# A change to a kernel

A Trainium2 kernel in raw Bass. Each change is traced through the code before it is run; then its result is given, and at the end why.

## The inputs

From the reference program:

~~~python
D_MODEL = 1024
BATCH = 1
SEQ = 512
DEPTH = 1
CHUNK = 64
Q_BLOCK = 128
NORM_EPS = 1e-6
MASK_VALUE = -1e30
TINY = 1e-30
MIX_WIDTH = D_MODEL
HGRN_HEADS = 4
HGRN_WIDTH = MIX_WIDTH // 4
HGRN_KEY_DIM = HGRN_WIDTH // HGRN_HEADS
HGRN_VAL_DIM = HGRN_WIDTH // HGRN_HEADS
POOL_WINDOWS = (2, 4, 8, 16)
POOL_GROUPS = len(POOL_WINDOWS)
POOL_WIDTH = MIX_WIDTH // 4
POOL_GROUP_DIM = POOL_WIDTH // POOL_GROUPS
FOX_HEADS = 8
FOX_WIDTH = MIX_WIDTH // 2
FOX_HEAD_DIM = FOX_WIDTH // FOX_HEADS
IN_WIDTHS = (HGRN_WIDTH, HGRN_WIDTH, HGRN_WIDTH, HGRN_WIDTH,
             POOL_WIDTH, POOL_WIDTH,
             FOX_WIDTH, FOX_WIDTH, FOX_WIDTH, FOX_WIDTH, FOX_HEADS)
IN_WIDTH = int(sum(IN_WIDTHS))
IN_SPLIT_POINTS = tuple(int(v) for v in np.cumsum(IN_WIDTHS)[:-1])
N_HEADS_A = 8
N_KV_A = 2
HEAD_DIM_A = 64
WINDOW = 128
BLOCK = 128
N_HEADS_B = 8
QK_NOPE = 64
QK_ROPE = 32
V_DIM_B = 64
Q_LORA = 256
KV_LORA = 128
ROPE_THETA = 10000.0
D_FF = 4 * D_MODEL
EPS = 1e-6
def setup_inputs(seed=0):
    out = dict(first_inputs(seed))
    for name, value in second_inputs(seed + 1).items():
        if name != "x":
            out[name + "_2"] = value
    return out
def setup_inputs(seed=0):
    import zlib
    import numpy as np
    out = dict(_drawn_inputs(seed))
    spreads = {}
    factors = {'pre_norm_mix_2': 3.064,
     'q_a_norm_2': 8.0,
     'kv_a_norm_2': 6.265,
     'post_norm_mix_2': 12.704,
     'pre_norm_mlp_2': 44.714,
     'post_norm_mlp_2': 64.474,
     'sinks_2': 8.0}
    for name, (base, spread) in spreads.items():
        noise = np.random.default_rng([zlib.crc32(name.encode()), seed]).standard_normal(out[name].shape)
        drawn = base * np.exp(spread * noise) if base else spread * noise
        out[name] = __import__('jax').numpy.asarray(drawn.astype(out[name].dtype))
    for name, factor in factors.items():
        out[name] = (out[name] * factor).astype(out[name].dtype)
    return out
~~~

## The kernel

This version passes the check below. Parts that the changes do not touch are left out, as marked.

~~~python
from contextlib import ExitStack
import numpy as np
import concourse.bass as bass
from concourse import mybir
F32 = mybir.dt.float32
F32R = mybir.dt.float32r
I32 = mybir.dt.int32
U8 = mybir.dt.uint8
ALU = mybir.AluOpType
ACT = mybir.ActivationFunctionType
AX = mybir.AxisListType
T = 512
# ... lines 13 to 15 left out
BIG = 3.0e38
# ... lines 17 to 28 left out
P_LB, P_HG, P_PS, P_QA, P_KV, P_FB, P_SINK = 48, 50, 52, 54, 56, 57, 58
NPAR = 66
C_ID, C_TRI, C_BLK, C_PERM, C_BAND, C_RST, C_COR, C_PW, C_FREQ, C_EPS, C_ONE, C_SEL, C_QS, C_KRM = (
# ... lines 32 to 57 left out
    return s
PLAN = stream_plan()
# ... lines 60 to 67 stand in the diff
    for quarter in range(4):
        t = at // 2 if at < 24 else 12 + (at - 24) * 7 // 8
        FILL1.setdefault(t, []).append((c, quarter))
        END1[c] = t
        at += 1
SILU1 = (("q", 0), ("gc", 0), ("gc", 1), ("q", 1), ("gc", 2), ("pb", 0), ("pb", 1), ("gc", 3), ("ga", 0), ("ga", 1))
SILU1_OF = {"q": ("w1e", 2, 1), "gc": ("w1c", 1, 0), "pb": ("w1e", 2, 5), "ga": ("w1e", 1, 8)}
SILU1_AT = [END1[CH[SILU1_OF[s][0], SILU1_OF[s][1] * p + SILU1_OF[s][2]]] + 1 for s, p in SILU1]
# ... lines 76 to 88 stand in the diff
del at, c, quarter, part, t
SIGNALS = {
    "gemm": "gemm", "score": "score", "turned": "tr", "weighted": "pv", "levels": "hl", "recurrence": "sg kp ho hs",
    "rows": "pm rot vp", "statistics": "ss sp sw",
    "weights_high": "hi", "exponent": "exp snk", "softmax_copied_act": "pta", "gate_steps": "ga1 ga2 ga3 fa fc le",
# ... lines 94 to 100 stand in the diff
    "residual": "yn xn yy yr xs", "latent": "cq kr qa cn ka va kn", "rotation": "rqs rks rx ro", "gated": "ma mb",
    "decayed": "u1 u2 qe ut", "window": "pa", "sum": "xa ya ca", "zero": "zero", "merged": "mg", "positions": "di",
    "rotated_kept": "ks qp",
}
SIGNAL_OF = {event: name for name, events in SIGNALS.items() for event in events.split()}
class Tally:
    def __init__(self, semaphore):
        self.semaphore, self.count, self.value, self.known = semaphore, {}, {}, False
    def up(self, *event):
        name = SIGNAL_OF[event[0]]
        n = self.count[name] = self.count.get(name, 0) + 1
        assert self.known or event not in self.value, event
        self.value[event] = n
        return self.semaphore(name), 1
    def to(self, *event):
        assert event in self.value or not self.known, event
        return self.semaphore(SIGNAL_OF[event[0]]), self.value.get(event, 1)
class Count:
# ... lines 119 to 122 left out
    reciprocal = memset = dma_start = wait_ge = then_inc = preload_act_table_set = op
def build(nc, A, out):
    with ExitStack() as ctx:
        def sb(name, shape, dt=F32):
# ... lines 127 to 138 left out
        par = sb("par", [128, NPAR])
        sm = sb("sm", [128, 64])
        ones = sb("ones", [128, 128])
        sel = sb("sel", [128, 8], F32R)
        WN = sb("WN", [128, 256])
        R, acc = sb("R", [128, T]), sb("acc", [128, T])
        S = [sb(f"S{i}", [128, T]) for i in range(4)]
        PT = [sb(f"PT{i}", [128, 4, 128]) for i in range(2)]
        MK = sb("MK", [128, T])
        tmp = [sb(f"tmp{i}", [128, T]) for i in range(4)]
        AR = sb("AR", [128, 28 * T])
        UP2, NCS = sb("UP2", [128, 528]), sb("NCS", [128, T], F32R)
# ... lines 151 to 153 left out
        ident = con[:, C_ID:C_ID + 128]
# ... lines 155 to 161 left out
        lbx, nsink, rcol, rv = sm[:, 12:16], sm[:, 48:56], sm[:, 56:60], sm[:, 60:64]
        def pcol(c, n=1):
            return par[:, c:c + n]
# ... lines 165 to 169 left out
        def col(k):
            return slice(128 * k, 128 * k + 128)
        def rows(b):
            return slice(64 * b, 64 * b + 64)
        VC = ar(0, 2048, 4, 512)
        QC = [ar(2048 + 1024 * i, 1024, 2, 512) for i in range(2)]
# ... lines 176 to 186 left out
        ND = ar(9216, 1024, 4, 256)
# ... lines 188 to 195 left out
        QA = ar(4096, 2048, 4, 512)
        KA = ar(6144, 512)
        VA = ar(7168, 512, 4, 128)
        CQ = ar(7680, 1536, 3, 512)
        QK = [ar(0, 2048, 4, 512), ar(4096, 2048, 4, 512)]
        VB = ar(2048, 2048, 4, 512)
# ... lines 202 to 217 left out
        up, to = tally.up, tally.to
        seat, lease = {}, {}
        def tenant(i, *back):
            before, lease[i] = lease.get(i), back
            seat[back] = PB[i]
            return PB[i], before
# ... lines 224 to 227 left out
        def quarter(k):
            return slice(32 * (k % 4), 32 * (k % 4) + 32)
        def landed(c):
# ... lines 231 to 246 stand in the diff
                3: (tmp[0][:], rcol, tmp[2][:], 1.0 / 256), 4: (tmp[3][:], rcol, S[0][:], 1.0 / 128)}
        SQX = [S[k][:] if k < 4 else ar(12288 + 512 * (k - 4), 512) for k in range(8)]
# ... lines 249 to 251 left out
        half_of = [slice(256 * x, 256 * x + 256) for x in range(2)]
# ... lines 253 to 263 left out
        def pe(e):
# ... lines 265 to 287 left out
            def four(name, banks, backs, xa, xb, high, low, order):
                got = [tenant(i, *back) for i, back in zip(banks, backs)]
                for n in range(4):
# ... lines 291 to 293 left out
                    for kk in range(2):
                        k = order[2 * n + kk]
                        first, last = n == kk == 0, n == 3 and kk == 1
# ... lines 297 to 322 left out
            def four_by_halves(name, banks, backs, s):
                got = [tenant(i, *back) for i, back in zip(banks, backs)]
                for n, x in ((0, 0), (1, 0), (2, 0), (0, 1), (1, 1), (2, 1), (3, 0), (3, 1)):
# ... lines 326 to 329 left out
                    for kk in range(2):
                        k = 2 * n + kk
                        first, last = n == kk == x == 0, n == 3 and kk == x == 1
# ... lines 333 to 410 left out
            spread(0, 6)
# ... lines 412 to 477 stand in the diff
                lhs, rhs = (UR[lv % 4], UR[lv % 4]) if m else (KH, QH)
# ... lines 479 to 552 left out
            for p in range(4):
                released[CH["w1c", p]] = ("sz", "gc", p)
                for w in range(2):
                    released[CH["w1q", 2 * p + w]] = ("qk", p, w)
            turns, bank = 0, None
# ... lines 558 to 566 stand in the diff
                    if 3 <= d < 11:
# ... lines 568 to 579 left out
                for c, q in FILL1.get(t, ()):
# ... lines 581 to 608 left out
                        e.wait_ge(*to(*before))
# ... lines 610 to 616 stand in the diff
            narrow(CH["w2r", 0], *tenant(1, "kr"))
            tile(CH["w2e", 0], *tenant(4, "qa", 1), hh, hl)
# ... lines 619 to 621 left out
            bank, before = tenant(6, "qa", 2)
# ... lines 623 to 651 left out
            def parted(m, second):
# ... lines 653 to 657 left out
                for k in range(4 * second, 4 * second + 4):
                    if m == 0:
                        e.wait_ge(*(to("ol", k - 4) if second else to("sl", k)))
# ... lines 661 to 665 left out
            turns = 0
# ... lines 667 to 680 stand in the diff
                    e.wait_ge(*to("va"))
                    for m in range(4):
                        i = e.transpose(values[:, col(m)], S[2][:, col(m)], ident)
                    i.then_inc(*up("vp"))
# ... lines 685 to 691 left out
                for c, q in FILL2.get(t, ()):
                    name, j, _ = PLAN[c]
# ... lines 694 to 797 left out
        def act(e):
# ... lines 799 to 809 left out
                    e.wait_ge(semaphore("par"), 16)
# ... lines 811 to 895 left out
            e.dma_start(par[:], A["par"]).then_inc(semaphore("par"), 16)
# ... lines 897 to 913 left out
            e.activation(lbx[:, 0:2], lbx[:, 0:2], ACT.Exp).then_inc(*up("le"))
# ... lines 915 to 917 left out
            e.activation(sel[:], con[:, C_SEL:C_SEL + 8], ACT.Copy).then_inc(*up("tri", 0))
            e.wait_ge(*to("zero", 7))
            e.activation(MK[:, T - 128:T], tri, ACT.Copy).then_inc(*up("tri"))
# ... lines 921 to 924 left out
            for m in range(4):
                e.activation(VC[:, m, :], seat["vc", m][:], ACT.Copy, scale=rtok[:, m:m + 1]).then_inc(*up("vc", m))
# ... lines 927 to 932 left out
            e.activation(e8, e8, ACT.Exp, scale=-1.0).then_inc(*up("fa", 1))
            e.wait_ge(*to("fa", 1))
            e.activation(e8, e8, ACT.Ln, bias=one[0:8]).then_inc(*up("fa", 2))
# ... lines 936 to 938 left out
            e.wait_ge(*to("nc"))
# ... lines 940 to 956 stand in the diff
                e.activation(PT[0][:, 0:w // 128, :], seat["pta", a, n][:, 0:w].rearrange("p (j s) -> p j s", s=128),
                             ACT.Copy).then_inc(*up("pta", a, n))
            for t in range(BEATS1):
                n, beat = divmod(t, 4)
                for p in range(2):
                    d = t - REC[p]
                    for lv in range(7):
                        if d == (lv if lv > 1 else 0):
                            m = LEVELS[lv]
                            U = UR[lv % 4].rearrange("p (n r) -> p n r", r=2 * m)
# ... lines 967 to 975 stand in the diff
                        hi(c + 2)
                for p in range(2):
                    d = t - END1[CH["w1e", 2 * p]]
                    z, x = ZG
                    if d == 2:
# ... lines 981 to 983 left out
                        e.activation(x, x, ACT.Exp, scale=-1.0).then_inc(*up("ga1", p, 1))
                        e.wait_ge(*to("ga1", p, 1))
                        e.activation(x, x, ACT.Ln, bias=one).then_inc(*up("ga1", p, 2))
                    if d == 4:
                        e.wait_ge(*to("gb", p, 0))
                        e.activation(BH, BH, ACT.Exp).then_inc(*up("ga2", p, 0))
                        e.wait_ge(*to("gb", p, 1))
                        e.activation(KH, x, ACT.Exp, scale=-1.0).then_inc(*up("ga2", p, 1))
                    if d == 6:
                        e.wait_ge(*to("gc", p, 0))
                        e.activation(z, z, ACT.Ln).then_inc(*up("ga3", p, 0))
                        e.wait_ge(*to("gc", p, 1))
                        e.activation(x, x, ACT.Ln, scale=float(2.0 ** 40)).then_inc(*up("ga3", p, 1))
                    if t == END1[CH["w1i", p]] + 1:
                        e.wait_ge(*(to("gemm", "ia") if p == 0 else to("gemm", CH["w1i", 1])))
                        for m in (2 * p, 2 * p + 1):
                            o = seat["ia", 2 * p + 1][:, 256 * (m % 2):256 * (m % 2) + 256]
                            e.activation(IA[:, m, :], o, ACT.Copy, scale=rtok[:, m:m + 1]).then_inc(*up("ia", m))
                    d = t - REC[p]
                    if d == 9:
                        e.wait_ge(*to("ux", p))
                        e.activation(UR[1], UR[1], ACT.Exp).then_inc(*up("uy", p))
                    if d == 10:
                        e.wait_ge(*to("bh", p))
                        e.activation(QE, BH, ACT.Exp).then_inc(*up("qx", p))
                        e.activation(eb, BH[:, 127:T:128], ACT.Exp).then_inc(*up("eb", p))
# ... lines 1010 to 1036 left out
                for p in range(4):
                    if t == FOX[p] + 1:
                        e.wait_ge(*to("fo", p))
# ... lines 1040 to 1046 left out
            e.activation(CS, S[0][:], ACT.Sin, scale=0.5).then_inc(*up("cs0"))
# ... lines 1048 to 1072 left out
            high("ch", CQ[:, 2, :], gh, 6, 2)
            hi(CH["w2g", 9])
# ... lines 1075 to 1083 stand in the diff
                        hi(c + 2)
                if t == 2:
                    e.wait_ge(*to("vp"))
                    e.activation(VA[:, :, :], seat["vt",][:].rearrange("p (m s) -> p m s", m=4),
                                 ACT.Copy).then_inc(*up("vt"))
                for j in range(16):
                    if t == END2[CH["w2g", j]] + 2:
# ... lines 1091 to 1100 left out
                for c, q in FILL2.get(t - 1, ()):
                    if PLAN[c][0] == "wvb":
                        e.wait_ge(*to("gemm", "vb" if q == 0 else c))
                        for m in (2 * q, 2 * q + 1):
                            e.activation(VB[:, m, :], seat["vb", m][:], ACT.Copy).then_inc(*up("vb", m))
                for p in range(4):
                    if t == END2[CH["wqk", p]] + 1:
# ... lines 1108 to 1125 stand in the diff
            for m in range(8):
                hi(CH["woab", m] + 2)
# ... lines 1128 to 1191 left out
        def dve(e):
# ... lines 1193 to 1204 left out
                e.tensor_tensor(low_, raw_of(c), high.bitcast(F32), ALU.subtract).then_inc(*up("lo", c))
# ... lines 1206 to 1225 left out
            def newton(name, v, x, *which):
# ... lines 1227 to 1230 left out
                e.scalar_tensor_tensor(x, v, 1.5, x, ALU.add, ALU.mult).then_inc(*up(name, *which))
            def root(s):
                _, cols, _, scale = STAT[s]
                e.wait_ge(*to("ss", s))
                e.tensor_scalar(rv, seat["sv", s][:, 0:4], scale, EPS, ALU.mult, ALU.add).then_inc(*up("sv", s))
# ... lines 1236 to 1238 left out
                e.tensor_tensor(DG.rearrange("p (c s) -> p c s", c=4),
                                ident.unsqueeze(1).to_broadcast([128, 4, 128]),
                                cols.unsqueeze(2).to_broadcast([128, 4, 128]), ALU.mult).then_inc(*up("dg", s))
# ... lines 1242 to 1244 left out
            def residual_half(s, k, x):
# ... lines 1246 to 1251 left out
                e.tensor_tensor(X[:, k, t], X[:, k, t], Y[:, k, t], ALU.add).then_inc(*up("xn", s, k, x))
# ... lines 1253 to 1265 left out
                lo(c + 13)
# ... lines 1267 to 1294 stand in the diff
                    e.wait_ge(*to("exp", a, n, 1))
# ... lines 1296 to 1305 stand in the diff
                e.tensor_copy(PT[1][:, 0:w // 128, :],
                              seat["ptd", a, n][:, 0:w].rearrange("p (j s) -> p j s", s=128)).then_inc(*up("ptd", a, n))
# ... lines 1308 to 1321 left out
            e.wait_ge(semaphore("par"), 16)
            e.tensor_tensor(lbx[:, 0:2], pcol(P_LB, 2), pcol(P_LB, 2), ALU.subtract).then_inc(*up("lb", 0))
            e.wait_ge(*to("le"))
            e.reciprocal(lbx[:, 2:4], lbx[:, 0:2]).then_inc(*up("lb", 1))
# ... lines 1326 to 1330 left out
            e.tensor_scalar(oml, nlb, -1.0, 1.0, ALU.mult, ALU.add).then_inc(*up("lb", 4))
# ... lines 1332 to 1366 left out
                e.tensor_tensor(NCS[r + 32:r + 40, :], NC, NCS[0:8, :].bitcast(F32), ALU.subtract).then_inc(*up("nl", b))
            e.wait_ge(*to("tri"))
            for t in range(BEATS1):
                n, beat = divmod(t, 4)
                for p in range(2):
# ... lines 1372 to 1393 left out
                    for lv in range(7):
                        if d == (lv if lv > 1 else 0):
                            m = LEVELS[lv]
                            n_ = T // (2 * m)
# ... lines 1398 to 1401 left out
                            if p and lv == 1:
# ... lines 1403 to 1416 stand in the diff
                        c = CH["w1q", 2 * p + w]
                        if t == END1[c] + 1:
                            e.wait_ge(*to("gemm", c))
                            if p > 1:
                                e.wait_ge(*to("score", 1, 4 * p - 5, 1))
                            e.scalar_tensor_tensor(QC[p % 2][:, w, :], seat["qk", p, w][:], (0.125, 1.0)[w], R[:],
                                                   ALU.mult, ALU.mult).then_inc(*up("qk", p, w))
                for k, ((s, p), start) in enumerate(zip(SILU1, SILU1_AT)):
                    z, o = ZS[k % 2], silu_out(s, p)
                    if t == start:
                        name, by, first = SILU1_OF[s]
                        e.wait_ge(*to("gemm", CH[name, by * p + first]))
# ... lines 1429 to 1432 left out
                        e.tensor_scalar(o, z, ZMIN, None, ALU.max).then_inc(*up("sm", s, p))
# ... lines 1434 to 1436 left out
                for p in range(2):
# ... lines 1438 to 1442 left out
                    if d == 3:
# ... lines 1444 to 1447 left out
                        e.scalar_tensor_tensor(x, z, 0.0, x, ALU.max, ALU.add).then_inc(*up("gb", p, 1))
# ... lines 1449 to 1453 left out
                        e.tensor_scalar(z, BH, CUT, None, ALU.max).then_inc(*up("gc", p, 0))
                        e.wait_ge(*to("ga2", p, 1))
                        e.tensor_scalar(x, BH, TINY, CUT, ALU.max, ALU.min).then_inc(*up("gc", p, 1))
# ... lines 1457 to 1534 left out
                        e.tensor_tensor(OG, seat["fo", p][:], GC[p % 2], ALU.mult).then_inc(*up("fo", p))
# ... lines 1536 to 1591 left out
            def queries(p):
                e.wait_ge(*to("gemm", CH["w2e", p - 1] if p else CH["w2k", 3]))
                e.scalar_tensor_tensor(QA[:, p, :], seat["qa", p][:], con[:, C_QS + p:C_QS + p + 1], R[:],
                                       ALU.mult, ALU.mult).then_inc(*up("qa", p))
            def latent(g):
# ... lines 1597 to 1601 left out
            def rotated(x, dst, scale, t1, *which):
# ... lines 1603 to 1605 left out
                e.scalar_tensor_tensor(x, x, scale, CS, ALU.mult, ALU.mult).then_inc(*up("rx", *which))
                e.wait_ge(*to("rx", *which))
                e.tensor_tensor(dst, x, t1[:], ALU.add).then_inc(*up("ro", *which))
# ... lines 1609 to 1623 left out
            e.tensor_tensor(KA, seat["ka",][:], R[:], ALU.mult).then_inc(*up("ka"))
            row(4)
            e.wait_ge(*to("rw", 4))
            latent(2)
            e.wait_ge(*to("gemm", CH["w2e", 4]))
            e.tensor_tensor(S[2][:], seat["va",][:], R[:], ALU.mult).then_inc(*up("va"))
# ... lines 1630 to 1636 stand in the diff
                if t == 7:
                    e.wait_ge(*to("rot", "rk"))
                    e.wait_ge(*to("sn"))
                    bank, r = seat["rks",], slice(64, 96)
                    e.tensor_tensor(tmp[3][r, :], bank[0:32, :], SN[0:32, :], ALU.mult).then_inc(*up("rx", "rk", 0))
                    e.tensor_tensor(KR[r, :], bank[r, :], CS[r, :], ALU.mult).then_inc(*up("rks"))
# ... lines 1643 to 1651 stand in the diff
                        lo(c + 2)
                for j in range(16):
# ... lines 1654 to 1660 stand in the diff
                        e.scalar_tensor_tensor(o, seat["gv", j][:], 0.5, R[:], ALU.mult, ALU.mult).then_inc(
                            *up("gv", j))
                for m in range(2):
                    if t == END2[CH["wqr", 0]] + 4 + m:
                        rotated(QR[:, m, :], QR[:, m, :], SC96, tmp[m], "rq", m)
                for p in range(4):
                    if t == END2[CH["wqk", p]] + 1:
# ... lines 1668 to 1682 stand in the diff
                c = CH["woab", m]
# ... lines 1684 to 1686 left out
                e.scalar_tensor_tensor(MG[:, m, :], SG_A[:, m, :], 1.0, seat["ma", m][:], ALU.add, ALU.mult).then_inc(
                    *up("ma", m))
                e.wait_ge(*to("gt", m))
                e.scalar_tensor_tensor(GB[:, m, :], GB[:, m, :], 1.0, seat["mb", m][:], ALU.add, ALU.mult).then_inc(
# ... lines 1691 to 1754 left out
        def pool(e):
# ... lines 1756 to 1781 left out
            for t in range(BEATS1):
                for p in range(2):
# ... lines 1784 to 1803 left out
                    if t == END1[CH["w1e", 4 + 2 * p]] + 1:
# ... lines 1805 to 1808 left out
                        for lv in range(2 if p == 0 else 4):
# ... lines 1810 to 1812 left out
                            e.tensor_tensor(dst[:, 2 * w - 1:528], cur[:, 2 * w - 1:528], cur[:, w - 1:528 - w],
                                            ALU.add).then_inc(*up("pa", p, lv))
# ... lines 1815 to 1817 left out
            e.dma_start(PIi[:, 0:T], A["pos"].to_broadcast([128, T])).then_inc(semaphore("po0"), 16)
# ... lines 1819 to 1831 left out
            e.tensor_tensor(tmp[0][:], tmp[0][:], tmp[1][:], ALU.add).then_inc(*up("ca"))
            def shared_key(s):
                for b in range(2):
                    e.tensor_copy(QK[s][64:96, 2 + b, :], KR[64:96, :]).then_inc(*up("ks", s, b))
            def rotated_queries(p):
                e.wait_ge(*to("ro", "rq", 1))
                for b in range(2):
                    h = 2 * p + b
                    g = h % 4
                    e.tensor_copy(QK[p % 2][64:96, b, :], QR[32 * g:32 * g + 32, h // 4, :]).then_inc(*up("qp", p, b))
# ... lines 1842 to 1852 stand in the diff
                e.wait_ge(*to("mb", m))
                e.tensor_tensor(MG[:, m, :], MG[:, m, :], GB[:, m, :], ALU.add).then_inc(*up("mg", m))
# ... lines 1855 to 1858 left out
            for m in (4, 5, 6):
                e.wait_ge(*to("yq", 3, m, 0))
                e.wait_ge(*(to("ya", 3, m - 1, 0) if m > 4 else to("ya", 3, 3)))
                e.tensor_tensor(acc[:, t], acc[:, t], tmp[m % 4][:, t], ALU.add).then_inc(*up("ya", 3, m, 0))
        def sync(e):
# ... lines 1864 to 1867 left out
            def load(c):
                name, j, _ = PLAN[c]
# ... lines 1870 to 1899 left out
        for program, _ in engines:
# ... lines 1901 to 1904 left out
        for program, engine in engines:
# ... lines 1906 to 1958 left out
def layout(inp):
    f = {n: np.asarray(v) for n, v in inp.items()}
# ... lines 1961 to 1966 stand in the diff
    a["w1i"] = w[:, 512:768].reshape(2, 4, 128, 256).transpose(0, 2, 1, 3).reshape(2, 128, 1024)
    a["w1e"] = tiles_e(np.concatenate([w[:, o:o + 128] for o in (256, 0, 384, 128, 1024, 1280, 1152, 1408, 768, 896)], 1))
    a["w1c"] = tiles_e(w[:, 3072:3584])
    o = f["w_out"][0]
# ... lines 1971 to 1977 stand in the diff
    a["w2e"] = tiles_e(np.concatenate([qa[:, 128:512], v[:, 2560:2816]], 1))
# ... lines 1979 to 1997 left out
    par = np.zeros((128, NPAR), np.float32)
    def put(c, vec):
        par[:, c:c + vec.size // 128] = vec.reshape(-1, 128).T
    for c, n in ((P_PRE1, "pre_norm_g"), (P_POST1, "post_norm_g"), (P_PREM, "pre_norm_mix_2"),
                 (P_POSTM, "post_norm_mix_2"), (P_PREF, "pre_norm_mlp_2"), (P_POSTF, "post_norm_mlp_2"),
                 (P_LB, "lower_bounds"), (P_HG, "hgrn_norm_g"), (P_PS, "pool_scale"), (P_QA, "q_a_norm_2"),
# ... lines 2004 to 2010 stand in the diff
    a["posc"] = f["positions_2"].reshape(4, 128).T
    return a
def kernel(**inputs):
# ... lines 2014 to 2017 left out
    for name, a in layout(inputs).items():
# ... lines 2019 to 2025 left out
~~~

## The check

Each version is built for the chip and then run in the instruction-level simulator with its race detector on. The run must end, and the outputs must be finite and agree with the reference within bounds. A version can fail by a data race, a semaphore race, a deadlock, NaN or inf, wrong values, a read of memory that it has not written, or a refusal by the build. The simulator fills memory that was never written with NaN and refuses most reads of bytes that still belong to an earlier tile.

## Change 1, to the kernel above

~~~diff
--- before.py
+++ after.py
@@ -60,8 +60,15 @@
 CH = {(name, j): c for c, (name, j, _) in enumerate(PLAN)}
 FAR_AT = CH["dne", 0]
 NARROW = {"w1f": P_PRE1, "w2r": P_PREM}
-STEPS = 16
-BEATS1 = 4 * STEPS + 16
+WIN = 8
+STEP = {1: [(p, (i,)) for p in range(4) for i in range(4)],
+        2: [(p, (2 * g, 2 * g + 1)) for p in range(4) for g in range(2)]
+        + [(p, i) for p in range(4) for i in ((0, 1), (2,), (3,))]}
+STEPS = {a: len(s) for a, s in STEP.items()}
+DONE = {(kind, p): max(n for n, s in enumerate(STEP[1 if kind == "fox" else 2]) if s[0] == p
+                       and (kind == "fox" or (n < WIN) == (kind == "window")))
+        for kind in ("fox", "window", "latent") for p in range(4)}
+BEATS1 = 4 * STEPS[1] + 16
 FILL1, END1 = {}, {}
 at = 0
 for c in range(CH["w1e", 0], CH["w1e", 9] + 1):
@@ -76,13 +83,13 @@
 SILU1_END = {s: t + 2 for s, t in zip(SILU1, SILU1_AT)}
 REC = [max(END1[CH["w1e", 2 * p]] + 7, SILU1_END["q", p]) + 1 for p in range(2)]
 POOLED = [END1[CH["w1e", 4 + 2 * p]] + 6 + 2 * p for p in range(2)]
-FOX = [max(16 * p + 20, SILU1_END["gc", p]) for p in range(4)]
+FOX = [max(4 * DONE["fox", p] + 8, SILU1_END["gc", p]) for p in range(4)]
 FILL2, END2 = {}, {}
-BEATS2 = 8 * STEPS + 8
+BEATS2 = 4 * STEPS[2] + 8
 at = 0
 for c in range(CH["w2g", 8], CH["w2g", 7] + 1):
     for part in range({"w2g": 4, "wqr": 2, "wvb": 2, "wqk": 1}[PLAN[c][0]]):
-        t = at * 69 // 38 if at < 38 else 70 + (at - 38) * 60 // 34
+        t = at * 81 // 72
         FILL2.setdefault(t, []).append((c, part))
         END2[c] = t
         at += 1
@@ -94,7 +101,7 @@
     "sigmoid": "sa gt", "decay": "ue qx uy eb hn nh", "features_high": "mh gmh ch oh sh xh uh",
     "mixed_kept": "ia oc oq pw vc", "latent_kept": "vt qr vb qn mo", "angle_act": "sn cs0 da", "ready_act": "tri",
     "squares": "xq cs2 c2 yq", "projection_kept": "yc y0 re", "root_act": "sl0 se wl we",
-    "weights_low": "lo", "maximum": "max", "reciprocal": "rc sus", "softmax": "norm", "softmax_copied_dve": "ptd",
+    "weights_low": "lo", "maximum": "max", "reciprocal": "rc sus snd", "softmax": "norm", "softmax_copied_dve": "ptd",
     "silu": "sz sm silu gv", "gate": "gz gb gf gc gs bh kh", "forget": "fz fb fs nc nl qk lb one", "span": "ud ux lv",
     "state": "kt st", "head_norm": "hv hr hg go", "window_mean": "pu wc wp po", "fox_out": "fo",
     "root": "sv rt n1 n2 dg rw r2", "features_low": "xl ml gml cl ol sl ul u2m", "angle": "ap an cs1 cos nd nk",
@@ -231,16 +238,32 @@
             if c < FAR_AT:
                 return semaphore(f"raw{c % NR}"), 16 * (c // NR + 1)
             return semaphore(f"far{(c - FAR_AT) % FAR}"), 16 * ((c - FAR_AT) // FAR + 1)
+        def windowed(a, n):
+            return a == 2 and n < WIN
         def step(a, n):
-            p, i = divmod(n % STEPS, 4)
-            lo = max(0, i - 1) if a == 2 and n < STEPS else 0
-            return p, i, lo, 128 * (i + 1 - lo)
+            p, blocks = STEP[a][n]
+            spans, at = [], 0
+            for i in blocks:
+                lo = max(0, i - 1) if windowed(a, n) else 0
+                spans.append((i, lo, at, 128 * (i + 1 - lo)))
+                at += spans[-1][3]
+            return p, spans
+        def width(a, n):
+            return sum(s[3] for s in step(a, n)[1])
+        def tiles_of(a, n):
+            spans = step(a, n)[1]
+            keys = {j: [s for s in spans if s[1] <= j <= s[0]] for j in range(spans[0][1], spans[-1][0] + 1)}
+            return sorted(keys.items(), key=lambda x: -len(x[1]))
         def head(a, n, b):
-            p = step(a, n)[0]
-            return p + 4 * b if a == 2 and n < STEPS else 2 * p + b
-        def scalars(n, b):
-            at = (2 * n + b) % 8
-            return [sm[:, 16 + 8 * x + at:17 + 8 * x + at] for x in range(4)]
+            p = STEP[a][n][0]
+            return p + 4 * b if windowed(a, n) else 2 * p + b
+        def event(name, a, n, b, x):
+            return (name, a, n, b) if x == len(STEP[a][n][1]) - 1 else (name, a, n, b, x)
+        def scalars(n, b, x=0, count=1):
+            at = 4 * (n % 2) + 2 * x + b
+            return [sm[:, 16 + 8 * y + at:16 + 8 * y + at + count] for y in range(4)]
+        def turn_beat(n):
+            return 1 if WIN <= n < STEPS[2] else 0
         def soft(n, b):
             return S[2 * (n % 2) + b]
         STAT = {0: (acc[:], rtok, R[:], 1.0 / D), 1: (acc[:], rtok, R[:], 1.0 / D), 2: (acc[:], rtok, R[:], 1.0 / D),
@@ -412,66 +435,79 @@
             tile(CH["w1q", 0], *tenant(7, "qk", 0, 0), hh, hl)
             tile(CH["w1q", 1], *tenant(5, "qk", 0, 1), hh, hl)
             def scores(a, n):
-                p, i, lo, w = step(a, n)
+                p, spans = step(a, n)
+                latent = a == 2 and not windowed(a, n)
                 bank = []
                 for b in range(2):
                     score, before = tenant(b, "max", a, n, b)
                     e.wait_ge(*to(*before))
                     bank.append(score)
-                first = n % 4 == 0
-                if a == 1:
-                    if first:
+                if spans[0][0] == 0:
+                    if a == 1:
                         e.wait_ge(*to("qk", p, 1))
-                    if n == 0:
-                        e.wait_ge(*to("nl", 1))
-                    for b in range(2):
-                        r = rows(b)
-                        e.matmul(bank[b][:, 0:w], sel[r, 2 * p + b:2 * p + b + 1].to_broadcast([64, 128]), NCS[r, 0:w],
-                                 start=True, stop=False)
-                    query = [QC[p % 2][rows(b), 0, col(i)] for b in range(2)]
-                    key = [QC[p % 2][rows(b), 1, 0:w] for b in range(2)]
-                elif n < STEPS:
-                    if first:
-                        e.wait_ge(*to("qa", p))
-                    if n == 0:
-                        e.wait_ge(*to("ka"))
-                    query = [QA[rows(b), p, col(i)] for b in range(2)]
-                    key = [KA[rows(b), 128 * lo:128 * i + 128] for b in range(2)]
-                else:
-                    if first:
+                        if n == 0:
+                            e.wait_ge(*to("nl", 1))
+                    elif latent:
                         e.wait_ge(*to("qn", p, 1))
                         e.wait_ge(*to("kn", p, 1))
                         e.wait_ge(*to("qp", p, 1))
-                    query = [QK[p % 2][0:96, b, col(i)] for b in range(2)]
-                    key = [QK[p % 2][0:96, 2 + b, 0:w] for b in range(2)]
-                parts = 2 if w > 256 and not (a == 2 and n >= STEPS) else 1
-                for x in range(parts):
-                    k = slice(w // parts * x, w // parts * (x + 1))
-                    for b in range(2):
-                        last = e.matmul(bank[b][:, k], query[b], key[b][:, k], start=a == 2, stop=x == parts - 1)
-                        if x == parts - 1:
-                            last.then_inc(*up("score", a, n, b))
+                    else:
+                        e.wait_ge(*to("qa", p))
+                        if n == 0:
+                            e.wait_ge(*to("ka"))
+                for y, (i, lo, at, w) in enumerate(spans):
+                    if a == 1:
+                        for b in range(2):
+                            r = rows(b)
+                            e.matmul(bank[b][:, at:at + w], sel[r, 2 * p + b:2 * p + b + 1].to_broadcast([64, 128]),
+                                     NCS[r, 0:w], start=True, stop=False)
+                        query = [QC[p % 2][rows(b), 0, col(i)] for b in range(2)]
+                        key = [QC[p % 2][rows(b), 1, 0:w] for b in range(2)]
+                    elif latent:
+                        query = [QK[p % 2][0:96, b, col(i)] for b in range(2)]
+                        key = [QK[p % 2][0:96, 2 + b, 0:w] for b in range(2)]
+                    else:
+                        query = [QA[rows(b), p, col(i)] for b in range(2)]
+                        key = [KA[rows(b), 128 * lo:128 * i + 128] for b in range(2)]
+                    parts = 2 if w > 256 and not latent else 1
+                    for x in range(parts):
+                        k0, k1 = w // parts * x, w // parts * (x + 1)
+                        for b in range(2):
+                            last = e.matmul(bank[b][:, at + k0:at + k1], query[b], key[b][:, k0:k1], start=a == 2,
+                                            stop=x == parts - 1)
+                            if x == parts - 1 and y == len(spans) - 1:
+                                last.then_inc(*up("score", a, n, b))
             def turn(a, n):
                 for b in range(2):
                     bank, before = tenant(b if a == 1 else 6 + b, ("pta", "ptd")[b], a, n)
                     e.wait_ge(*to(*before))
                     e.wait_ge(*to("norm", a, n, b))
-                    for j in range(step(a, n)[3] // 128):
-                        i = e.transpose(bank[:, col(j)], soft(n, b)[:, col(j)], ident)
+                    m = 0
+                    for j, spans in tiles_of(a, n):
+                        for _, lo, at, _ in spans:
+                            k = at + 128 * (j - lo)
+                            i = e.transpose(bank[:, col(m)], soft(n, b)[:, k:k + 128], ident)
+                            m += 1
                     i.then_inc(*up("tr", a, n, b))
             def weighted(a, n):
-                p, i, lo, _ = step(a, n)
-                if n % 4 == 0:
-                    before = tenant(3, *(("fo", p) if a == 1 else ("sl", p) if n < STEPS else ("mo", p)))[1]
+                p, spans = step(a, n)
+                window = windowed(a, n)
+                if spans[0][0] == 0:
+                    before = tenant(3, *(("fo", p) if a == 1 else ("sl", p) if window else ("mo", p)))[1]
                     e.wait_ge(*to(*before))
                 bank = PB[3]
                 e.wait_ge(*to("pta", a, n))
                 e.wait_ge(*to("ptd", a, n))
-                for j in range(lo, i + 1):
+                m, tiles = 0, tiles_of(a, n)
+                for y, (j, spans) in enumerate(tiles):
+                    c = len(spans)
+                    i = spans[0][0]
                     for b in range(2):
                         h = 2 * p + b
-                        v = VC[:, j, rows(h)] if a == 1 else VA[:, j, rows(b)] if n < STEPS else VB[:, j, rows(h)]
-                        x = e.matmul(bank[rows(b), col(i)], v, PT[b][:, j - lo, :], start=j == lo, stop=j == i)
+                        v = VC[:, j, rows(h)] if a == 1 else VA[:, j, rows(b)] if window else VB[:, j, rows(h)]
+                        soft_t = PT[b][:, m:m + c, :].rearrange("p j s -> p (j s)")
+                        x = e.matmul(bank[rows(b), 128 * i:128 * (i + c)], v, soft_t, start=y == 0, stop=y == len(tiles) - 1)
+                    m += c
                 x.then_inc(*up("pv", a, n))
             def level(p, lv):
                 m = LEVELS[lv]
@@ -558,9 +594,9 @@
             for t in range(BEATS1):
                 n, beat = divmod(t, 4)
                 if beat == 0:
-                    if 1 < n <= STEPS + 1:
+                    if 1 < n <= STEPS[1] + 1:
                         weighted(1, n - 2)
-                    if 0 < n < STEPS:
+                    if 0 < n < STEPS[1]:
                         scores(1, n)
                 for p in range(2):
                     d = t - REC[p]
@@ -610,7 +646,7 @@
                     some(c, 2 * q, 2, bank, hh, hl)
                 if t == 1:
                     scores(1, 0)
-                if beat == 1 and 0 < n <= STEPS:
+                if beat == 1 and 0 < n <= STEPS[1]:
                     turn(1, n - 1)
             project(1, "o1", gh, gl, "mh", "ml", ORDER1)
             four_by_halves("w2k", (7, 2, 3, 0), [("cq", 0), ("cq", 1), ("cq", 2), ("qa", 0)], 1)
@@ -667,14 +703,14 @@
             for t in range(BEATS2):
                 n, beat = divmod(t, 4)
                 if beat == 0:
-                    if n == 2 * STEPS + 1:
+                    if n == STEPS[2] + 1:
                         parted(0, 0)
-                    if 1 < n <= 2 * STEPS + 1:
+                    if 1 < n <= STEPS[2] + 1:
                         weighted(2, n - 2)
-                    if n < 2 * STEPS:
+                    if n < STEPS[2]:
                         scores(2, n)
-                    if 0 < n <= 2 * STEPS:
-                        turn(2, n - 1)
+                if beat == turn_beat(n) and 0 < n <= STEPS[2]:
+                    turn(2, n - 1)
                 if t == 1:
                     values, before = tenant(7, "vt")
                     e.wait_ge(*to(*before))
@@ -940,17 +976,20 @@
             for b in range(2):
                 e.activation(NCS[64 * b:64 * b + 8, :], NC, ACT.Copy).then_inc(*up("nh", b))
             def exponents(a, n):
-                w = step(a, n)[3]
-                for b in range(2):
-                    nm, su, _, ex = scalars(n, b)
-                    s = soft(n, b)[:, 0:w]
-                    e.wait_ge(*to("max", a, n, b))
-                    e.activation(s, s, ACT.Exp, bias=nm, scale=-1.0, accum_out=su).then_inc(*up("exp", a, n, b))
-                    if a == 2 and n < STEPS:
-                        e.activation(ex, pcol(P_SINK + head(a, n, b)), ACT.Exp, bias=nm).then_inc(
-                            *up("snk", n, b))
+                spans = step(a, n)[1]
+                for x, (_, _, at, w) in enumerate(spans):
+                    for b in range(2):
+                        nm, su, _, _ = scalars(n, b, x)
+                        s = soft(n, b)[:, at:at + w]
+                        e.wait_ge(*to(*event("max", a, n, b, x)))
+                        e.activation(s, s, ACT.Exp, bias=nm, scale=-1.0, accum_out=su).then_inc(
+                            *up(*event("exp", a, n, b, x)))
+                if windowed(a, n):
+                    ex = scalars(n, 0, 0, 2 * len(spans))[3]
+                    e.wait_ge(*to("snd", n))
+                    e.activation(ex, ex, ACT.Exp).then_inc(*up("snk", n))
             def turned(a, n):
-                w = step(a, n)[3]
+                w = width(a, n)
                 e.wait_ge(*to("tr", a, n, 0))
                 if n:
                     e.wait_ge(*to("pv", a, n - 1))
@@ -967,9 +1006,9 @@
                             e.wait_ge(*to("ud", p, lv))
                             e.activation(U[:, :, m:2 * m], U[:, :, m:2 * m], ACT.Exp).then_inc(*up("ue", p, lv, 0))
                             e.activation(U[:, :, 0:m], U[:, :, 0:m], ACT.Exp, scale=-1.0).then_inc(*up("ue", p, lv, 1))
-                if beat == 0 and n < STEPS:
+                if beat == 0 and n < STEPS[1]:
                     exponents(1, n)
-                if beat == 2 and 0 < n <= STEPS:
+                if beat == 2 and 0 < n <= STEPS[1]:
                     turned(1, n - 1)
                 for c, end in END1.items():
                     if t == end - 1:
@@ -1075,9 +1114,9 @@
             tanhs = 0
             for t in range(BEATS2):
                 n, beat = divmod(t, 4)
-                if beat == 0 and n < 2 * STEPS:
+                if beat == 0 and n < STEPS[2]:
                     exponents(2, n)
-                if beat == 1 and 0 < n <= 2 * STEPS:
+                if beat == turn_beat(n) + 1 and 0 < n <= STEPS[2]:
                     turned(2, n - 1)
                 for c, end in END2.items():
                     if t == end - 1:
@@ -1108,18 +1147,18 @@
                         s = p % 2
                         e.wait_ge(*to("gemm", CH["wqk", p]))
                         if p:
-                            e.wait_ge(*to("score", 2, STEPS + 4 * (p - 1) - 1 if p > 1 else STEPS - 1, 1))
+                            e.wait_ge(*to("score", 2, DONE["latent", p - 2] if p > 1 else WIN - 1, 1))
                         for b in range(2):
                             e.activation(QK[s][0:64, b, :], seat["qn", p, 1][rows(b), :], ACT.Copy,
                                          scale=SC96).then_inc(*up("qn", p, b))
-                    if t == 16 * p + 20:
-                        e.wait_ge(*to("pv", 2, 4 * p + 3))
+                    if t == 4 * DONE["window", p] + 8:
+                        e.wait_ge(*to("pv", 2, DONE["window", p]))
                         e.activation(gh[:, p, :], seat["sl", p][:], ACT.Copy, scale=0.5).then_inc(*up("sh", p))
-                    if t == 64 + 16 * p + 20:
-                        e.wait_ge(*to("pv", 2, STEPS + 4 * p + 3))
+                    if t == 4 * DONE["latent", p] + 8:
+                        e.wait_ge(*to("pv", 2, DONE["latent", p]))
                         e.wait_ge(*to("ro", "rq", 1))
                         e.activation(OB[p], seat["mo", p][:], ACT.Copy, scale=0.5).then_inc(*up("mo", p))
-                    if t == max(64 + 16 * p + 21, END2[CH["wqk", 3]] + 1):
+                    if t == max(4 * DONE["latent", p] + 9, END2[CH["wqk", 3]] + 1):
                         e.wait_ge(*to("gemm", CH["wqk", 3]))
                         e.wait_ge(*to("mo", p))
                         high("oh", OB[p], gh, 4 + p, p)
@@ -1267,28 +1306,33 @@
             def low(name, src, h, l, k, *which):
                 e.tensor_tensor(l[:, k, :], src, h[:, k, :].bitcast(F32), ALU.subtract).then_inc(*up(name, *which))
             def maxima(a, n):
-                p, i, _, w = step(a, n)
-                for b in range(2):
-                    h = head(a, n, b)
-                    e.wait_ge(*to("score", a, n, b))
-                    if n > 1:
-                        e.wait_ge(*to("tr", a, n - 2, b))
-                    if a == 2 and n == 1:
-                        e.wait_ge(*to("vp"))
-                    if a == 2 and n < STEPS:
-                        e.tensor_tensor_reduce(soft(n, b)[:, 0:w], seat["max", a, n, b][:, 0:w], ND[:, i, 256 - w:256],
-                                               -float(2.0 ** -(h + 1)), nsink[:, h:h + 1], ALU.add, ALU.min,
-                                               scalars(n, b)[0]).then_inc(*up("max", a, n, b))
-                    else:
-                        e.tensor_tensor_reduce(soft(n, b)[:, 0:w], seat["max", a, n, b][:, 0:w], MK[:, T - w:T],
-                                               -1.0, BIG, ALU.add, ALU.min,
-                                               scalars(n, b)[0]).then_inc(*up("max", a, n, b))
+                p, spans = step(a, n)
+                for x, (i, _, at, w) in enumerate(spans):
+                    for b in range(2):
+                        s, k = soft(n, b)[:, at:at + w], seat["max", a, n, b][:, at:at + w]
+                        e.wait_ge(*to("score", a, n, b))
+                        if n > 1 and x == 0:
+                            e.wait_ge(*to("tr", a, n - 2, b))
+                        if a == 2 and n == 1:
+                            e.wait_ge(*to("vp"))
+                        if windowed(a, n):
+                            e.tensor_tensor_reduce(s, k, ND[:, i, 256 - w:256], -float(2.0 ** -(head(a, n, b) + 1)),
+                                                   nsink[:, 2 * p + b:2 * p + b + 1], ALU.add, ALU.min,
+                                                   scalars(n, b, x)[0]).then_inc(*up(*event("max", a, n, b, x)))
+                        else:
+                            e.tensor_tensor_reduce(s, k, MK[:, T - w:T], -1.0, BIG, ALU.add, ALU.min,
+                                                   scalars(n, b, x)[0]).then_inc(*up(*event("max", a, n, b, x)))
+                if windowed(a, n):
+                    c = len(spans)
+                    nm, _, _, ex = (y.rearrange("p (x b) -> p x b", b=2) for y in scalars(n, 0, 0, 2 * c))
+                    e.wait_ge(*to("max", a, n, 1))
+                    e.tensor_tensor(ex, nm, pcol(P_SINK + 2 * p, 2).unsqueeze(1).to_broadcast([128, c, 2]),
+                                    ALU.add).then_inc(*up("snd", n))
             def normal(a, n):
-                w = step(a, n)[3]
-                at = 2 * n % 8
-                su, rc, ex = (sm[:, 16 + 8 * x + at:18 + 8 * x + at] for x in (1, 2, 3))
-                if a == 2 and n < STEPS:
-                    e.wait_ge(*to("snk", n, 1))
+                spans = step(a, n)[1]
+                _, su, rc, ex = scalars(n, 0, 0, 2 * len(spans))
+                if windowed(a, n):
+                    e.wait_ge(*to("snk", n))
                     e.tensor_tensor(su, su, ex, ALU.add).then_inc(*up("sus", n))
                     e.wait_ge(*to("sus", n))
                 else:
@@ -1296,10 +1340,11 @@
                 e.reciprocal(rc, su).then_inc(*up("rc", a, n))
                 e.wait_ge(*to("rc", a, n))
                 for b in range(2):
-                    s = soft(n, b)[:, 0:w]
-                    e.tensor_scalar(s, s, rc[:, b:b + 1], None, ALU.mult).then_inc(*up("norm", a, n, b))
+                    for x, (_, _, at, w) in enumerate(spans):
+                        s = soft(n, b)[:, at:at + w]
+                        e.tensor_scalar(s, s, scalars(n, b, x)[2], None, ALU.mult).then_inc(*up(*event("norm", a, n, b, x)))
             def turned(a, n):
-                w = step(a, n)[3]
+                w = width(a, n)
                 e.wait_ge(*to("tr", a, n, 1))
                 if n:
                     e.wait_ge(*to("pv", a, n - 1))
@@ -1403,14 +1448,14 @@
                                 e.wait_ge(*to("kp", 0))
                             e.tensor_tensor(U, bv, bv[:, :, m - 1:m].to_broadcast([128, n_, 2 * m]),
                                             ALU.subtract).then_inc(*up("ud", p, lv))
-                if beat == 0 and n < STEPS:
+                if beat == 0 and n < STEPS[1]:
                     maxima(1, n)
-                if beat == 2 and 0 < n <= STEPS:
+                if beat == 2 and 0 < n <= STEPS[1]:
                     turned(1, n - 1)
                 for c, end in END1.items():
                     if t == end + 1:
                         lo(c + 2)
-                if beat == 3 and n < STEPS:
+                if beat == 3 and n < STEPS[1]:
                     normal(1, n)
                 for p in range(1, 4):
                     for w in range(2):
@@ -1630,7 +1675,7 @@
             latent_low(2)
             for t in range(BEATS2):
                 n, beat = divmod(t, 4)
-                if beat == 0 and n < 2 * STEPS:
+                if beat == 0 and n < STEPS[2]:
                     maxima(2, n)
                 if t == 0:
                     lo(CH["w2g", 9])
@@ -1643,9 +1688,9 @@
                     e.wait_ge(*to("rx", "rk", 0))
                     e.wait_ge(*to("rks"))
                     e.tensor_tensor(KR[r, :], KR[r, :], tmp[3][r, :], ALU.add).then_inc(*up("ro", "rk"))
-                if beat == 1 and 0 < n <= 2 * STEPS:
+                if beat == turn_beat(n) + 1 and 0 < n <= STEPS[2]:
                     turned(2, n - 1)
-                if beat == 2 and n < 2 * STEPS:
+                if beat == 2 and n < STEPS[2]:
                     normal(2, n)
                 for c, end in END2.items():
                     if t == end + 1:
@@ -1654,7 +1699,7 @@
                     if t == END2[CH["w2g", j]] + 1:
                         e.wait_ge(*to("gemm", CH["w2g", j]))
                         if j < 8:
-                            e.wait_ge(*to("pv", 2, STEPS - 1))
+                            e.wait_ge(*to("pv", 2, WIN - 1))
                         else:
                             e.wait_ge(semaphore("keep"), 16)
                         o = GB[:, j, :] if j < 8 else SG_A[:, j - 8, :]
@@ -1668,15 +1713,15 @@
                         s = p % 2
                         e.wait_ge(*to("gemm", CH["wqk", p]))
                         if p:
-                            e.wait_ge(*to("score", 2, STEPS + 4 * (p - 1) - 1 if p > 1 else STEPS - 1, 1))
+                            e.wait_ge(*to("score", 2, DONE["latent", p - 2] if p > 1 else WIN - 1, 1))
                         for b in range(2):
                             e.tensor_copy(QK[s][0:64, 2 + b, :], seat["kn", p, 1][rows(b), :]).then_inc(
                                 *up("kn", p, b))
-                    if t == 16 * p + 21:
+                    if t == 4 * DONE["window", p] + 9:
                         e.wait_ge(*to("sh", p))
                         e.scalar_tensor_tensor(gl[:, p, :], seat["sl", p][:], 0.5, gh[:, p, :].bitcast(F32),
                                                ALU.mult, ALU.subtract).then_inc(*up("sl", p))
-                    if t == max(64 + 16 * p + 21, END2[CH["wqk", 3]] + 1) + 1:
+                    if t == max(4 * DONE["latent", p] + 9, END2[CH["wqk", 3]] + 1) + 1:
                         e.wait_ge(*to("oh", p))
                         low("ol", OB[p], gh, gl, 4 + p, p)
             for m in range(8):
@@ -1842,11 +1887,11 @@
             e.wait_ge(*to("ro", "rk"))
             shared_key(0)
             rotated_queries(0)
-            e.wait_ge(*to("score", 2, STEPS - 1, 1))
+            e.wait_ge(*to("score", 2, WIN - 1, 1))
             shared_key(1)
             rotated_queries(1)
             for p in (2, 3):
-                e.wait_ge(*to("score", 2, STEPS + 4 * (p - 1) - 1, 1))
+                e.wait_ge(*to("score", 2, DONE["latent", p - 2], 1))
                 rotated_queries(p)
             for m in range(8):
                 e.wait_ge(*to("ma", m))
@@ -1961,6 +2006,7 @@
     w = f["w_in"][0]
     z = np.zeros((1024, 24), w.dtype)
     a = {"xT": f["x"][0].T}
+    pairs = [0, 4, 1, 5, 2, 6, 3, 7]
     a["w1f"] = narrow(np.concatenate([w[:, 3584:3592], z], 1))
     a["w1v"] = tiles_k(w[:, 2560:3072], range(8))
     a["w1q"] = tiles_e(np.concatenate([w[:, o + 128 * p:o + 128 * p + 128] for p in range(4) for o in (1536, 2048)], 1))
@@ -1971,7 +2017,6 @@
     a["o1k"] = tiles_k(o[:, 0:512], ORDER1)
     a["o1e"] = tiles_e(o[:, 512:1024])
     v = f["w_in_2"][0]
-    pairs = [0, 4, 1, 5, 2, 6, 3, 7]
     qa = v[:, 2048:2560].reshape(1024, 8, 64)[:, pairs].reshape(1024, 512)
     a["w2k"] = tiles_k(np.concatenate([v[:, 2816:3200], qa[:, 0:128]], 1), range(8))
     a["w2r"] = narrow(v[:, 3200:3232])
@@ -2004,7 +2049,7 @@
                  (P_KV, "kv_a_norm_2")):
         put(c, f[n][0])
     par[0:8, P_FB] = f["fox_f_bias"][0]
-    par[:, P_SINK:P_SINK + 8] = f["sinks_2"][0][None, :]
+    par[:, P_SINK:P_SINK + 8] = f["sinks_2"][0][pairs][None, :]
     a["par"] = par
     a["con"], a["msk"] = shape_constants()
     a["pos"] = f["positions_2"].reshape(1, 512)
~~~

### Trace

1. The diff, in order.
- Constants: `WIN = 8`, `STEP`, dict `STEPS` {1: 16, 2: 20}, `DONE`, `FOX`, `BEATS2` and the `FILL2` pacing.
- `SIGNALS`: adds `snd` to `reciprocal`.
- Helpers: `step` returns spans; `tiles_of`, `event`, `scalars` (parity 2 instead of 4), `turn_beat`.
- PE: `scores` (banks 0, 1), `turn` (banks 6, 7 in layer 2) and `weighted` (bank 3) work on several query blocks.
- ACT: `exponents`, `turned`, beats of `sh`, `mo`, `oh`.
- DVE: `maxima`, `snd`, `normal`, `turned`, beats of `sl`, `ol`.
- Pool: waits renamed. Host: `P_SINK` permuted by `pairs`.

2. Constants. Layer 1 keeps 16 one-block steps. `DONE["fox", p]` = 4p+3, so `FOX` starts at 16p+20 as before, and `BEATS1` stays 80. Layer 2 has windows n = 0..7 (`DONE` 2p+1) and latent n = 8..19 (`DONE` 10, 13, 16, 19). `BEATS2` = 88. The last `weighted(2, 19)` falls at t = 84, and `4*19+8` = 84 for `mo` 3, then `oh` 85 and `ol` 86. All are inside the loop.

3. Widths. Window (0,1): spans (0,0,0,128), (1,0,128,256), total 384. Window (2,3): (2,1,0,256), (3,2,256,256), total 512. Latent: 384, 384, 512. One PSUM bank, one S row and four PT tiles suffice each time.

4. Do `turn` and `weighted` agree on tile order? For window (2,3), `tiles_of` sorts to j=2 (two spans), j=1, j=3. `turn` takes k = 128, 256 for j=2, k = 0 for j=1, k = 384 for j=3. `weighted` then multiplies tiles 0..1 into columns 256:512, tile 2 into 256:384 and tile 3 into 384:512. Each PT tile meets its own value block and query columns. For (0,1), j=0 covers 0:256 and j=1 covers 128:256. The two sides match.

5. PSUM accumulate bits. `start=y == 0` covers every column of the group because the widest key comes first, so later matmuls add. The next group of the same p starts in the same bank and, as the Trainium skill's PSUM page states, clears bits and not data; the earlier columns are already complete, so their values stay. In `scores`, layer 2 starts each span on its own columns with one matmul, so clearing earlier bits loses nothing. Columns whose last matmul lacks `stop` also occur in layer 1's halved scores, and that flag has no effect on hardware per that page. Values hold.

6. Scalars. `at = 4*(n%2)+2*x+b` lies in 0..7, so columns 16..47 are unchanged. Can step n overwrite what n-2 still uses? `maxima(n)` waits on `tr` of n-2 for both b during x=0, before x=1. `tr` follows `norm`, which follows `rc`, `sus` and `exp` of n-2. All readers of nm, su, rc and ex have ended. For n = 0, 1 in layer 2 the S rows are reused across layers, long after layer 1's last norm. For n > 1, closed by `e.wait_ge(*to("tr", a, n - 2, b))`.

7. Events. `event` gives the plain name to the last x. DVE issues max as x outer, b inner; the plain b=0 event has a higher count than every x=0 event. The bank's next tenant waits on that plain `max`, so both spans are read. `norm` runs b outer, x inner, so plain (b) covers both spans of b. A full `norm` wait therefore covers what `turn` transposes.

8. Sink path. `snd` waits `max(a,n,1)`, which covers all nm writes; it writes ex = nm + sink. ACT waits `snd`, exponentiates ex in place and raises `snk` after its `exp` increments on the same semaphore. `normal` waits `snk`, then adds over 2·len(spans) columns. The order (x b) matches 2x+b. `snd`, `sus`, `rc` all come from DVE, so the `reciprocal` semaphore has one issuer. The added instruction before the next DVE work has its RAW waits.

9. Sinks by head. Old head was p+4b. `pairs`[2p+b] = p+4b, so permuted column 2p+b holds the same sink. The slope still uses `head`. `nsink` comes from left-out lines reading `par`; being elementwise, it permutes too. Operands of `snd` are SBUF on DVE, legal.

10. `turn_beat`. For n = 8..19, `turn(n-1)` runs at beat 1, and both `turned` at beat 2, DVE's before `normal(n)`. For n = 20 it is beat 0 (t = 80), `turned` at 81, `weighted(18)` at 80, `weighted(19)` at 84. At n = 8: turn(7) at 33, turned at 34, weighted(7) at 36. No engine waits for a thing queued behind it.

11. Bank 3 handover. `sh` p at 8p+12 and `sl` p at 8p+13 precede the next p's first `weighted` at 8p+16. For p=3, 36 and 37 precede 40. `mo` p at 4·DONE+8 precedes the next at 4·DONE+12.

12. Deadlock by pacing? `scores(2, 8)` is issued at t = 32 and waits `qn`, `kn`, `qp` of pair 0; these need `wqk` 0 to end by t = 30, so its fill index must be at most 27, and `wqr` must end by about 26. The next pairs need `wqk` 1 by 42, `wqk` 2 by 54, `wqk` 3 by 66. The order of `PLAN` is in left-out lines. The old pacing bounds `wqk` 0 at index 34 or less, `wqk` 2 at 52 or less and `wqk` 3 at 61 or less, which neither proves nor refutes the new limits. 64 gate parts, 2, 2 and 4 make 72, so the last index 71 gives t = 79, inside 88. Index steps still map to distinct beats. This stays the open risk.

13. QK reuse. `wqk` p ≥ 2 waits the last score of pair p-2 (`DONE["latent", p-2]` = 10, 11+2 = 13), and slot 1, which overlays QA at 4096, waits `score(2, WIN-1)`. Pool uses the same counts. Gates j < 8 wait `pv(2, 7)`, issued at t = 36, while their first end is near t = 46 if they follow the first 38 parts. `oh` still waits `wqk` 3 before overwriting gh.

14. Weighing: values, PSUM bits, scalar reuse and semaphore counts all close on printed lines. The riskiest new access is the parity-2 reuse of the scalar columns, closed by the `tr` wait of step 6. A remaining threat is a hang at t = 32 if `wqk` 0 stands late in the unprinted stream order; no printed line shows that. The forecast is a pass.

Verdict before the run: it passes the check (chance of passing: 75 in 100).

### Result

The version passed the check.

## Why change 1 passed

A near version failed with a data race:

~~~text
PsumBankConflict: PSUM bank conflict (core 0): DVE READ(PB0) and the earlier PE WRITE(PB0) both use PSUM bank 0, partitions 0-31, and nothing orders them: the earlier instruction is PE instruction #1771 and engine DVE is only synchronized with PE instructions through #1769.
Prior Instruction I-2229 :  PE Matmult out=[dt.float32@PB0_set+128:[[512, 128], [1, 256]]] in=[dt.float32@AR_set+6144:[[14336, 64], [1, 256]], dt.float32@AR_set+4224:[[14336, 64], [1, 128]]] start_tensor_calc=True stop_tensor_calc=True tile_size=(64, 128) tile_position=(0, 0)  update:S[s_score]++1
[cut]
~~~

From that version to this one:

~~~diff
--- before.py
+++ after.py
@@ -476,6 +476,6 @@
                             last = e.matmul(bank[b][:, at + k0:at + k1], query[b], key[b][:, k0:k1], start=a == 2,
                                             stop=x == parts - 1)
-                            if x == parts - 1:
-                                last.then_inc(*up(*event("score", a, n, b, y)))
+                            if x == parts - 1 and y == len(spans) - 1:
+                                last.then_inc(*up("score", a, n, b))
             def turn(a, n):
                 for b in range(2):
@@ -1311,5 +1311,5 @@
                     for b in range(2):
                         s, k = soft(n, b)[:, at:at + w], seat["max", a, n, b][:, at:at + w]
-                        e.wait_ge(*to(*event("score", a, n, b, x)))
+                        e.wait_ge(*to("score", a, n, b))
                         if n > 1 and x == 0:
                             e.wait_ge(*to("tr", a, n - 2, b))
~~~

The weak place is a bank holding two query spans. For a = 2, n = 0, `scores` writes span 0 to columns 0:128 of bank b and span 1 to 128:384. `maxima` on DVE then reads the spans separately.

The guard is `if x == parts - 1 and y == len(spans) - 1:` with `up("score", a, n, b)`, and `maxima` waits `to("score", a, n, b)` even for x = 0. No read of the bank starts before its last matmul of the step. The next writer of that bank waits on the plain `max`, which follows both spans' reads.

The near version raised `score` per span through `event`. DVE could start on span 0 with PE still writing span 1. The message fits: PE #1771 writes `PB0_set+128`, 256 wide, from `AR_set+6144` (KA) and `AR_set+4224` (QA, block 1). That is span 1, b = 0, while DVE is ordered only through #1769, likely span 0, b = 0. The columns are disjoint, yet the bank and partitions are shared.

The deciding rule is in the message and in the Trainium skill's PSUM page: two engines may not touch one bank and quadrant at once, whatever the address. On the chip it raises PSUM_COLLISION. Neither version was run on a chip (not run).

The trace in hindsight. The forecast was right. The deciding hazard was never examined, though: step 7 followed `max` and `norm` through `event` but not the `score` signal, and step 14 put the most risk on the scalar columns. The condition `y == len(spans) - 1` is quoted nowhere, so the pass was reached without closing the place where the near version failed. Step 12 rested on the left-out order of `PLAN`; the pass settles that no hang occurs at t = 32 or later in the simulator. Step 9's `nsink` lines are also left out, and the pass supports its reading. Step 13's t = 46 for the gates was conditional on that same unseen order.

To carry over. When a step is changed to put several spans in one PSUM bank, check that the reader's first wait covers the writer's last matmul into that bank and quadrant, not only the matmul for the columns being read.
